# Deferring the opening RMS normalisation of the retention phase behind later projections, and moving some elementwise work from VectorE to GpSimd

A Trainium2 kernel in Tile, reviewed for correctness before it was run.

## The reference

~~~python
import jax, jax.numpy as jnp
from jax import lax
import numpy as np
D_MODEL = 1024
BATCH = 1
SEQ = 1024
DEPTH = 2
DEC_BATCH = 1
DEC_SEQ = 32
PAST_LEN = 256
CHUNK = 64
N_MIXERS = 2
N_RET_LAYERS = (DEPTH + 1) // 2
N_GLA_LAYERS = DEPTH // 2
RET_HEADS = 4
RET_DK = D_MODEL // RET_HEADS
RET_DV = 2 * D_MODEL // RET_HEADS
RET_QK = RET_HEADS * RET_DK
RET_V = RET_HEADS * RET_DV
ROPE_BASE = 10000.0
GLA_HEADS = 4
GLA_DK = D_MODEL // 2 // GLA_HEADS
GLA_DV = D_MODEL // GLA_HEADS
GLA_QK = GLA_HEADS * GLA_DK
GLA_V = GLA_HEADS * GLA_DV
GLA_GATE_RANK = 16
GLA_TAU = 16.0
D_FF = 2816
CONV_W = 3
EPS = 1e-6
kernel_name = "hybrid_retention_gla_convffn_step"
def rmsnorm(x, g):
    xf = x.astype(jnp.float32)
    y = xf * lax.rsqrt(jnp.mean(xf * xf, axis=-1, keepdims=True) + EPS)
    return (y * g.astype(jnp.float32)).astype(x.dtype)
def rotary(x, pos):
    half = x.shape[-1] // 2
    inv = ROPE_BASE ** (-jnp.arange(half, dtype=jnp.float32) / half)
    ang = pos.astype(jnp.float32)[:, None] * inv[None, :]
    cos = jnp.cos(ang)[None, :, None, :]
    sin = jnp.sin(ang)[None, :, None, :]
    x1, x2 = x[..., :half], x[..., half:]
    return jnp.concatenate([x1 * cos - x2 * sin, x1 * sin + x2 * cos], axis=-1)
def run_chunked(step, S0, seqs):
    T = seqs[0].shape[1]
    if T <= CHUNK:
        return step(S0, seqs)
    n = T // CHUNK
    def to_chunks(a):
        return jnp.moveaxis(a.reshape((a.shape[0], n, CHUNK) + a.shape[2:]), 1, 0)
    S, out = lax.scan(step, S0, tuple(to_chunks(a) for a in seqs))
    out = jnp.moveaxis(out, 0, 1)
    return S, out.reshape((out.shape[0], T) + out.shape[3:])
def retention_chunk(S, xs, log_gamma):
    q, k, v = xs
    L = q.shape[1]
    idx = jnp.arange(L, dtype=jnp.float32)
    diff = idx[:, None] - idx[None, :]
    lg = log_gamma[:, None, None]
    decay = jnp.where(diff[None] >= 0.0, jnp.exp(lg * jnp.maximum(diff, 0.0)[None]), 0.0)
    scores = jnp.einsum('bihd,bjhd->bhij', q, k) * decay[None]
    intra = jnp.einsum('bhij,bjhe->bihe', scores, v)
    q_dec = jnp.exp(log_gamma[:, None] * (idx[None, :] + 1.0))
    cross = jnp.einsum('bihd,hi,bhde->bihe', q, q_dec, S)
    k_dec = jnp.exp(log_gamma[:, None] * (L - 1.0 - idx[None, :]))
    S_new = jnp.exp(log_gamma * L)[None, :, None, None] * S + jnp.einsum('bjhd,hj,bjhe->bhde', k, k_dec, v)
    return S_new, intra + cross
def retention_mixer(h, S0, pos, w_in, gn_g, w_out):
    B, T, _ = h.shape
    proj = h @ w_in
    q, k, v, g = jnp.split(proj, [RET_QK, 2 * RET_QK, 2 * RET_QK + RET_V], axis=-1)
    q = rotary(q.astype(jnp.float32).reshape(B, T, RET_HEADS, RET_DK), pos)
    k = rotary(k.astype(jnp.float32).reshape(B, T, RET_HEADS, RET_DK), pos) * (RET_DK ** -0.5)
    v = v.astype(jnp.float32).reshape(B, T, RET_HEADS, RET_DV)
    log_gamma = jnp.log1p(-jnp.exp2(-5.0 - jnp.arange(RET_HEADS, dtype=jnp.float32)))
    step = lambda S, xs: retention_chunk(S, xs, log_gamma)
    S, o = run_chunked(step, S0.astype(jnp.float32), (q, k, v))
    mu = jnp.mean(o, axis=-1, keepdims=True)
    var = jnp.mean(jnp.square(o - mu), axis=-1, keepdims=True)
    o = (o - mu) * lax.rsqrt(var + EPS) * gn_g.astype(jnp.float32)[None, None]
    o = o.reshape(B, T, RET_V).astype(h.dtype)
    return (jax.nn.silu(g) * o) @ w_out, S
def gla_chunk(S, xs):
    q, k, v, lg = xs
    L = q.shape[1]
    b = jnp.cumsum(lg, axis=1)
    causal = jnp.tril(jnp.ones((L, L), dtype=bool))
    expo = b[:, :, None] - b[:, None, :]
    expo = jnp.where(causal[None, :, :, None, None], expo, -jnp.inf)
    A = jnp.einsum('bihd,bjhd,bijhd->bhij', q, k, jnp.exp(expo))
    intra = jnp.einsum('bhij,bjhe->bihe', A, v)
    cross = jnp.einsum('bihd,bhde->bihe', q * jnp.exp(b), S)
    bL = b[:, -1]
    S_new = jnp.exp(bL)[..., None] * S + jnp.einsum('bjhd,bjhe->bhde', k * jnp.exp(bL[:, None] - b), v)
    return S_new, intra + cross
def gla_mixer(h, S0, w_in, w_a2, b_a, norm_g, w_out):
    B, T, _ = h.shape
    proj = h @ w_in
    q, k, v, r, a = jnp.split(proj, [GLA_QK, 2 * GLA_QK, 2 * GLA_QK + GLA_V, 2 * GLA_QK + 2 * GLA_V], axis=-1)
    q = q.astype(jnp.float32).reshape(B, T, GLA_HEADS, GLA_DK)
    k = k.astype(jnp.float32).reshape(B, T, GLA_HEADS, GLA_DK) * (GLA_DK ** -0.5)
    v = v.astype(jnp.float32).reshape(B, T, GLA_HEADS, GLA_DV)
    lg = jax.nn.log_sigmoid((a @ w_a2 + b_a).astype(jnp.float32)) / GLA_TAU
    lg = lg.reshape(B, T, GLA_HEADS, GLA_DK)
    S, o = run_chunked(gla_chunk, S0.astype(jnp.float32), (q, k, v, lg))
    o = o * lax.rsqrt(jnp.mean(o * o, axis=-1, keepdims=True) + EPS) * norm_g.astype(jnp.float32)[None, None]
    o = o.reshape(B, T, GLA_V).astype(h.dtype)
    return (jax.nn.silu(r) * o) @ w_out, S
def conv_ffn(h, conv_state, w_up, conv_w, conv_b, w_down):
    u = h @ w_up
    T = u.shape[1]
    ext = jnp.concatenate([conv_state.astype(u.dtype), u], axis=1)
    c = conv_b + ext[:, 0:T] * conv_w[0]
    for j in range(1, CONV_W):
        c = c + ext[:, j:j + T] * conv_w[j]
    gate, val = jnp.split(c, 2, axis=-1)
    return (jax.nn.silu(gate) * val) @ w_down, ext[:, T:]
def trunk(x, pos, ret_states, gla_states, conv_states,
          norm_mix, norm_ffn, norm_final,
          ret_w_in, ret_gn_g, ret_w_out,
          gla_w_in, gla_w_a2, gla_b_a, gla_norm_g, gla_w_out,
          ffn_w_up, ffn_conv_w, ffn_conv_b, ffn_w_down):
    new_ret, new_gla, new_conv = [], [], []
    for i in range(DEPTH):
        h = rmsnorm(x, norm_mix[i])
        j = i // N_MIXERS
        if i % N_MIXERS == 0:
            y, S = retention_mixer(h, ret_states[j], pos, ret_w_in[j], ret_gn_g[j], ret_w_out[j])
            new_ret.append(S)
        else:
            y, S = gla_mixer(h, gla_states[j], gla_w_in[j], gla_w_a2[j], gla_b_a[j], gla_norm_g[j], gla_w_out[j])
            new_gla.append(S)
        x = x + y
        h = rmsnorm(x, norm_ffn[i])
        y, cs = conv_ffn(h, conv_states[i], ffn_w_up[i], ffn_conv_w[i], ffn_conv_b[i], ffn_w_down[i])
        new_conv.append(cs)
        x = x + y
    return rmsnorm(x, norm_final), jnp.stack(new_ret), jnp.stack(new_gla), jnp.stack(new_conv)
def setup_inputs(seed: int = 0) -> dict:
    key = jax.random.key(seed)
    ks = jax.random.split(key, 24)
    nrm = lambda k, shape, s: jax.random.normal(k, shape, dtype=jnp.float32) * s
    D = D_MODEL
    return {
        "x_prompt": nrm(ks[0], (BATCH, SEQ, D), 1.0),
        "x_sample": nrm(ks[1], (DEC_BATCH, DEC_SEQ, D), 1.0),
        "state_ret": nrm(ks[2], (N_RET_LAYERS, DEC_BATCH, RET_HEADS, RET_DK, RET_DV), 0.5),
        "state_gla": nrm(ks[3], (N_GLA_LAYERS, DEC_BATCH, GLA_HEADS, GLA_DK, GLA_DV), 0.5),
        "cache_conv": nrm(ks[4], (DEPTH, DEC_BATCH, CONV_W - 1, 2 * D_FF), 1.0),
        "norm_mix": 1.0 + nrm(ks[5], (DEPTH, D), 0.02),
        "norm_ffn": 1.0 + nrm(ks[6], (DEPTH, D), 0.02),
        "norm_final": 1.0 + nrm(ks[7], (D,), 0.02),
        "ret_w_in": nrm(ks[8], (N_RET_LAYERS, D, 2 * RET_QK + 2 * RET_V), D ** -0.5),
        "ret_gn_g": 1.0 + nrm(ks[9], (N_RET_LAYERS, RET_HEADS, RET_DV), 0.02),
        "ret_w_out": nrm(ks[10], (N_RET_LAYERS, RET_V, D), RET_V ** -0.5),
        "gla_w_in": nrm(ks[11], (N_GLA_LAYERS, D, 2 * GLA_QK + 2 * GLA_V + GLA_GATE_RANK), D ** -0.5),
        "gla_w_a2": nrm(ks[12], (N_GLA_LAYERS, GLA_GATE_RANK, GLA_QK), GLA_GATE_RANK ** -0.5),
        "gla_b_a": nrm(ks[13], (N_GLA_LAYERS, GLA_QK), 0.01),
        "gla_norm_g": 1.0 + nrm(ks[14], (N_GLA_LAYERS, GLA_HEADS, GLA_DV), 0.02),
        "gla_w_out": nrm(ks[15], (N_GLA_LAYERS, GLA_V, D), GLA_V ** -0.5),
        "ffn_w_up": nrm(ks[16], (DEPTH, D, 2 * D_FF), D ** -0.5),
        "ffn_conv_w": nrm(ks[17], (DEPTH, CONV_W, 2 * D_FF), CONV_W ** -0.5),
        "ffn_conv_b": nrm(ks[18], (DEPTH, 2 * D_FF), 0.01),
        "ffn_w_down": nrm(ks[19], (DEPTH, D_FF, D), D_FF ** -0.5),
    }
def reference(x_prompt, x_sample, state_ret, state_gla, cache_conv,
              norm_mix, norm_ffn, norm_final,
              ret_w_in, ret_gn_g, ret_w_out,
              gla_w_in, gla_w_a2, gla_b_a, gla_norm_g, gla_w_out,
              ffn_w_up, ffn_conv_w, ffn_conv_b, ffn_w_down):
    weights = (norm_mix, norm_ffn, norm_final,
               ret_w_in, ret_gn_g, ret_w_out,
               gla_w_in, gla_w_a2, gla_b_a, gla_norm_g, gla_w_out,
               ffn_w_up, ffn_conv_w, ffn_conv_b, ffn_w_down)
    B = x_prompt.shape[0]
    ret0 = jnp.zeros((N_RET_LAYERS, B, RET_HEADS, RET_DK, RET_DV), jnp.float32)
    gla0 = jnp.zeros((N_GLA_LAYERS, B, GLA_HEADS, GLA_DK, GLA_DV), jnp.float32)
    conv0 = jnp.zeros((DEPTH, B, CONV_W - 1, 2 * D_FF), x_prompt.dtype)
    pos_p = jnp.arange(x_prompt.shape[1], dtype=jnp.int32)
    y_prompt, ret_p, gla_p, conv_p = trunk(x_prompt, pos_p, ret0, gla0, conv0, *weights)
    pos_s = PAST_LEN + jnp.arange(x_sample.shape[1], dtype=jnp.int32)
    y_sample, ret_s, gla_s, conv_s = trunk(x_sample, pos_s, state_ret, state_gla, cache_conv, *weights)
    return (y_prompt, y_sample, ret_p, ret_s, gla_p, gla_s, conv_p, conv_s)
_drawn_inputs = setup_inputs
def setup_inputs(seed=0):
    import zlib
    import numpy as np
    out = dict(_drawn_inputs(seed))
    spreads = {}
    factors = {'norm_final': 2.859,
     'ret_gn_g': 3.52,
     'gla_b_a': 8.0,
     'gla_norm_g': 6.459,
     'ffn_conv_b': 5.482}
    for name, (base, spread) in spreads.items():
        noise = np.random.default_rng([zlib.crc32(name.encode()), seed]).standard_normal(out[name].shape)
        drawn = base * np.exp(spread * noise) if base else spread * noise
        out[name] = __import__('jax').numpy.asarray(drawn.astype(out[name].dtype))
    for name, factor in factors.items():
        out[name] = (out[name] * factor).astype(out[name].dtype)
    return out
~~~

## The kernel before

This version passed the check below.

Parts that the change does not touch are left out, as marked.

~~~python
from contextlib import ExitStack
import numpy as np
import concourse.bass as bass
import concourse.tile as tile
from concourse import mybir
from concourse._compat import with_exitstack
F32 = mybir.dt.float32
F32R = mybir.dt.float32r
U32 = mybir.dt.uint32
AF = mybir.ActivationFunctionType
ALU = mybir.AluOpType
PSUM = bass.MemoryType.PSUM
P = 128
D = 1024
KT = 8
TP = 1024
TS = 32
T = TP + TS
PAST = 256
CH = [(0, 352), (352, 352), (704, 352)]
TH = 264
CQ = [(c * TH, TH) for c in range(4)]
CM = [(0, 384), (384, 384), (768, 288)]
RH, RDK, RDV = 4, 256, 512
GH, GDK, GDV = 4, 128, 256
NF = 22
NUP = 44
EPS = 1e-6
TAU = 16.0
LEVELS = (64, 32, 16, 8, 4, 2, 1)
LOW = (8, 4, 2, 1)
GAMMA = [1.0 - 2.0 ** (-5 - h) for h in range(RH)]
def minors(c):
    c0, n = CM[c]
    out = []
    o = 0
    while o < n:
        ln = min(128, n - o)
        out.append((o, c0 + o, ln))
        o += ln
    return out
@with_exitstack
def trunk_kernel(ctx: ExitStack, tc: tile.TileContext, io):
    nc = tc.nc
    V, S, G, PE = nc.vector, nc.scalar, nc.gpsimd, nc.tensor
    def pool(name, bufs=1, **kw):
        return tc.tile_pool(name=name, bufs=bufs, reuse_waits="tile", **kw)
# ... lines 48 to 51 left out
    def const(name, shape, dt=F32, pl=None):
        t = (pl or cp).tile(shape, dt, tag=name, name=name)
        nc.sync.dma_start(t, io[name])
        return t
    def order(ins, after):
        tc.add_manual_dep(ins.ins, after.ins.name,
# ... lines 58 to 60 left out
    XA = bp.tile([P, 2 * KT * T], F32R, tag="XA", name="XA")
    xh, xl = [XA[:, j * KT * T:(j + 1) * KT * T].rearrange("p (k t) -> p k t", k=KT) for j in range(2)]
    R = bp.tile([P, T], F32, tag="R", name="R")
    rc = bp.tile([P, 12], F32, tag="rc", name="rc")
    gcol = const("gcol", [P, 5, KT])
    ones = cp.tile([P, P], F32, tag="ones", name="ones")
    V.memset(ones, 1.0)
    cnt = [0]
    def uid():
        cnt[0] += 1
        return cnt[0]
    def raw_tile(name):
        return wp.tile([P, D], F32, tag="raw", name=name, bufs=3)
    def w_tile(name):
        return wp.tile([P, D], F32R, tag="w", name=name, bufs=10)
    def load_w(src, dst=None):
        i = uid()
        raw = raw_tile(f"raw{i}")
        nc.sync.dma_start(raw, src)
        hi, lo = dst or (w_tile(f"whi{i}"), w_tile(f"wlo{i}"))
        S.copy(hi, raw)
        V.tensor_tensor(lo, raw, hi.bitcast(F32), op=ALU.subtract)
        return hi, lo
    ahead = {}
    def preload(*keys):
        for k in keys:
            ahead[k] = load_w(io[k[0]][k[1:]])
    def weights(*key):
        return ahead.pop(key) if key in ahead else load_w(io[key[0]][key[1:]])
    def proj(ps, w, c0, n):
        hi, lo = w
        for kt in range(KT):
            k = slice(kt * P, kt * P + P)
            rh = xh[:, kt, c0:c0 + n]
            PE.matmul(ps, hi[:, k], rh, start=kt == 0, stop=False)
            PE.matmul(ps, hi[:, k], xl[:, kt, c0:c0 + n], start=False, stop=False)
            PE.matmul(ps, lo[:, k], rh, start=False, stop=kt == KT - 1)
    def sumsq(ss, kt, src, n, on_dve=False):
        def square(dst):
            if on_dve:
                V.tensor_tensor(dst, src, src, op=ALU.mult)
            else:
                S.activation(dst, src, AF.Square)
        s_ = ss[kt % len(ss)]
        if kt < len(ss):
            square(s_[:, :n])
            if n < 384:
                G.memset(s_[:, n:], 1.0)
        else:
            sq = nps[0].tile([P, 384], F32, tag="sq", name=f"sq{uid()}", bufs=2)
            square(sq[:, :n])
            eng = V if kt % 2 == 0 else G
            eng.tensor_tensor(s_[:, :n], s_[:, :n], sq[:, :n], op=ALU.add)
    def split_x(idx, src, kt, c0, n):
        g = gcol[:, idx, kt:kt + 1]
        S.activation(xh[:, kt, c0:c0 + n], src, AF.Copy, scale=g)
        V.scalar_tensor_tensor(xl[:, kt, c0:c0 + n], src, g, xh[:, kt, c0:c0 + n].bitcast(F32),
                               op0=ALU.mult, op1=ALU.subtract)
    last_r = [None]
    def rms_a(ss, c, ps, again=False, after=None):
# ... lines 121 to 125 left out
        for m in range(3):
            for s_ in ss:
                mm = PE.matmul(ps[:, m:m + 1], s_[:, m * P:m * P + P], ones[:, 0:1],
                               start=s_ is ss[0], stop=s_ is ss[-1])
                if after is not None:
                    order(mm, after)
        tm = nps[0].tile([P, 2, 3], F32, tag="tm", name=f"tm{i}", bufs=2)
        m_, t_ = tm[:, 0], tm[:, 1]
        r_ = rc[:, 3 * c:3 * c + 3]
        V.tensor_scalar(m_, ps[:, 0:3], 1.0 / D, EPS, op0=ALU.mult, op1=ALU.add)
        last_r[0] = S.activation(t_, m_, AF.Sqrt)
        V.reciprocal(r_, t_)
        V.tensor_tensor(t_, r_, r_, op=ALU.mult)
        V.scalar_tensor_tensor(t_, t_, -0.5, m_, op0=ALU.mult, op1=ALU.mult)
        V.scalar_tensor_tensor(r_, t_, 1.5, r_, op0=ALU.add, op1=ALU.mult)
        dg = nps[0].tile([P, 3, P], F32, tag="dg", name=f"dg{i}", bufs=1)
        V.tensor_tensor(dg, ident.unsqueeze(1).to_broadcast([P, 3, P]),
                        r_.unsqueeze(2).to_broadcast([P, 3, P]), op=ALU.mult)
        return dg
    def rms_b(dg, c, ps, copy=True):
        c0, n = CM[c]
        PE.matmul(ps[:, :n], ones, dg.rearrange("p m t -> p (m t)")[:, :n], start=True, stop=True)
        if copy:
            S.copy(R[:, c0:c0 + n], ps[:, :n])
    def new_ss(depth=1):
        return [nps[0].tile([P, 384], F32, tag="ss", name=f"ss{uid()}", bufs=2 * depth) for _ in range(2)]
    def sample_x(pl):
        xs = pl.tile([P, KT, P], F32R, tag="xs", name=f"xs{uid()}")
        for j in range(4):
            S.copy(xs[:, :, j * TS:j * TS + TS], (xh if j < 3 else xl)[:, :, TP:T].bitcast(F32))
        return xs
    def value_rows(ps, w, t0, xs):
        for kt in range(KT):
            hi, lo = w(kt)
            if t0 < TP:
                ah = xh[:, kt, t0:t0 + P]
                PE.matmul(ps, ah, hi, start=kt == 0, stop=False)
                PE.matmul(ps, ah, lo, start=False, stop=False)
                PE.matmul(ps, xl[:, kt, t0:t0 + P], hi, start=False, stop=kt == KT - 1)
                continue
            if kt:
                PE.matmul(ps[:3 * TS], xs[:, kt, 0:3 * TS], lo, start=False, stop=False)
            PE.matmul(ps, xs[:, kt], hi, start=kt == 0, stop=kt == KT - 1)
            if kt == 0:
                PE.matmul(ps[:3 * TS], xs[:, kt, 0:3 * TS], lo, start=False, stop=False)
    def stack_left(dst, src, scale):
        a, b, c, d = [dst[j:j + TS] for j in range(0, P, TS)]
        S.activation(a, src, AF.Copy, scale=scale)
        V.scalar_tensor_tensor(b, src, scale, a.bitcast(F32), op0=ALU.mult, op1=ALU.subtract)
        S.activation(c, src, AF.Copy, scale=scale)
        S.activation(d, src, AF.Copy, scale=scale)
    def stack_v(dst, ps):
        l = slice(2 * TS, 3 * TS)
        S.activation(dst, ps, AF.Copy, scale=rc[:, 8:9])
        V.scalar_tensor_tensor(dst[l], ps[l], rc[l, 8:9], dst[l].bitcast(F32),
                               op0=ALU.mult, op1=ALU.subtract)
    scr_o = [io["scr_or"], io["scr_og"]]
    scr_x = io["scr_x"]
    ident = cp.tile([P, P], F32, tag="ident", name="ident")
# ... lines 185 to 187 left out
    def gla_constants(gp):
        ba = gp.tile([P, GH], F32, tag="ba", name="ba")
        smask = gp.tile([P, 384], F32, tag="smask", name="smask")
        dmask = gp.tile([P, P], F32, tag="dmask", name="dmask")
        lmask = gp.tile([P, 4, P // 2], U32, tag="lmask", name="lmask")
        wa = gp.tile([P, KT, 32], F32R, tag="wa", name="wa")
        w2s = gp.tile([96, GH * GDK], F32R, tag="w2s", name="w2s")
# ... lines 195 to 200 left out
        nc.sync.dma_start(war, io["w_ga"])
        S.copy(wa[:, :, 0:16], war)
        V.tensor_tensor(wa[:, :, 16:32], war, wa[:, :, 0:16].bitcast(F32), op=ALU.subtract)
        w2r = raw_tile("w2r")[:32, :GH * GDK]
        nc.sync.dma_start(w2r, io["w2s"])
        S.copy(w2s[0:32], w2r)
        S.copy(w2s[32:64], w2r)
        V.tensor_tensor(w2s[64:96], w2r, w2s[0:32].bitcast(F32), op=ALU.subtract)
    def retention():
        es = ExitStack()
        pp = es.enter_context(pool("rps", space=PSUM))
        rk = es.enter_context(pool("rk"))
        S.preload_act_table_set("sqrt_and_others")
        def rsm(name):
            return pp.tile([P, 512], F32, tag="sm", name=name, bufs=2)
        def rot_proj(w, c):
            c0, n = CM[c]
            ps = pp.tile([P, 2, 512], F32, tag="pj", name=f"pj{uid()}", bufs=2)
            for d in range(2):
                proj(ps[:, d, :n], w[d], c0, n)
            return ps
        def rot(ps, c, j):
            i = uid()
            c0, n = CM[c]
            tcs = rk.tile([P, 2, 384], F32, tag="tcs", name=f"tc{i}")
            tsn = rk.tile([P, 2, 384], F32, tag="tsn", name=f"ts{i}")
            cb = cos[:, c0:c0 + n].unsqueeze(1).to_broadcast([P, 2, n])
            sb = sin[:, c0:c0 + n].unsqueeze(1).to_broadcast([P, 2, n])
            V.tensor_tensor(tcs[:, :, :n], ps[:, :, :n], cb, op=ALU.mult)
            V.tensor_tensor(tsn[:, :, :n], ps[:, :, :n], sb, op=ALU.mult)
            q = (rp if j else rk).tile([P, 2, 384], F32, tag=f"qk{j}", name=f"qk{i}", bufs=3)
            G.tensor_tensor(q[:, 0, :n], tcs[:, 0, :n], tsn[:, 1, :n], op=ALU.subtract)
            G.tensor_tensor(q[:, 1, :n], tsn[:, 0, :n], tcs[:, 1, :n], op=ALU.add)
            return q
        xs, w01 = [], []
        with pool("x0", bufs=3, side="right") as xp, pool("x0n", side="right") as nps[0]:
            for c, (c0, n) in enumerate(CM):
                xc = xp.tile([P, KT, 384], F32, tag="xc", name=f"xc{c0}")
                step = 2 if c == 0 else 8
                for kt in range(0, KT, step):
                    nc.sync.dma_start(xc[:, kt:kt + step, :n], io["xT"][:, kt:kt + step, c0:c0 + n])
                    if c == 0 and kt in (0, 6):
                        w01.append(load_w(io["w_rqk"][0, kt // 6]))
                xs.append(xc)
            ones_ident()
            cos = const("cos", [P, T], pl=rk)
            sin = const("sin", [P, T], pl=rk)
            rmask = const("rmask", [P, RH, P], pl=rk)
            rcol = const("rcol", [P, RH, 4], pl=rk)
            qs0 = []
            for c, (c0, n) in enumerate(CM):
                ss = new_ss(2)
                for kt in range(KT):
                    split_x(0, xs[c][:, kt, :n], kt, c0, n)
                    sumsq(ss, kt, xs[c][:, kt, :n], n, kt % 2)
                ps = rot_proj(w01, c)
                dg = rms_a(ss, c, pp.tile([P, 512], F32, tag="sm", name=f"pn{uid()}", bufs=2), True)
                rms_b(dg, c, pp.tile([P, 512], F32, tag="sm", name=f"pr{uid()}", bufs=2))
                V.tensor_tensor(cos[:, c0:c0 + n], cos[:, c0:c0 + n], R[:, c0:c0 + n], op=ALU.mult)
                V.tensor_tensor(sin[:, c0:c0 + n], sin[:, c0:c0 + n], R[:, c0:c0 + n], op=ALU.mult)
                qs0.append(rot(ps, c, 0))
        rp = es.enter_context(pool("rp"))
        def rotary(h, j):
            w = [load_w(io["w_rqk"][h, 2 * j + d]) for d in range(2)]
            return [rot(rot_proj(w, c), c, j) for c in range(3)]
        def split_state(st):
            i = uid()
            sh = rp.tile([P, 2, RDV], F32R, tag="Sh", name=f"Sh{i}", bufs=2)
            sl = rp.tile([P, 2, RDV], F32R, tag="Sl", name=f"Sl{i}", bufs=2)
            S.copy(sh, st)
            V.tensor_tensor(sl, st, sh.bitcast(F32), op=ALU.subtract)
            return sh, sl
        xs = sample_x(rp)
        for h in range(RH):
            qs = rotary(h, 0) if h else qs0
            ks = rotary(h, 1)
            wv = [load_w(io["w_rv"][h, t]) for t in range(4)]
# ... lines 278 to 281 left out
            for m in range(9):
                i = uid()
                t0 = m * P
                L = P if m < 8 else TS
# ... lines 286 to 293 left out
                pss = pp.tile([P, 512], F32, tag="sm", name=f"pss{i}", bufs=2)
# ... lines 295 to 297 left out
                pm = rp.tile([P, P], F32, tag="pm", name=f"pm{i}", bufs=2)
                V.tensor_tensor(pm[:L, :L], pss[:L, :L], rmask[:L, h, :L], op=ALU.mult)
                ph = rp.tile([P, P], F32R, tag="ph", name=f"ph{i}", bufs=2)
                if samp:
                    stack_left(ph[:, :L], pm[:L, :L], 1.0)
                else:
                    pl = rp.tile([P, P], F32R, tag="pl", name=f"pl{i}", bufs=2)
                    S.copy(ph, pm)
                    V.tensor_tensor(pl, pm, ph.bitcast(F32), op=ALU.subtract)
                pk = pp.tile([P, 2, P], F32, tag="sm", name=f"pk{i}", bufs=2)
                for d in range(2):
                    PE.transpose(pk[:L, d], kv[:, d, off:off + L], ident)
                kh = rp.tile([P, 2, P], F32R, tag="kh", name=f"kh{i}", bufs=2)
# ... lines 311 to 313 left out
                else:
                    kl = rp.tile([P, 2, P], F32R, tag="kl", name=f"kl{i}", bufs=2)
                    S.activation(kh, pk, AF.Copy, scale=kd)
                    V.scalar_tensor_tensor(kl, pk, kd, kh.bitcast(F32), op0=ALU.mult, op1=ALU.subtract)
                if m == 8:
                    st = s_in
                cross = st is not None
                if cross:
                    sh, sl = split_state(st)
                    qh = rp.tile([P, 2, P], F32R, tag="qh", name=f"qh{i}", bufs=2)
                    ql = rp.tile([P, 2, P], F32R, tag="ql", name=f"ql{i}", bufs=1)
                    S.copy(qh[:, :, :L], qv[:, :, off:off + L])
                    V.tensor_tensor(ql[:, :, :L], qv[:, :, off:off + L], qh[:, :, :L].bitcast(F32),
                                    op=ALU.subtract)
                psv = pp.tile([P, RDV], F32, tag="v", name=f"psv{i}")
                def wpart(kt):
                    e = slice((kt % 2) * RDV, (kt % 2) * RDV + RDV)
                    return [w[:, e] for w in wv[kt // 2]]
                value_rows(psv, wpart, t0, xs)
                if norm is not None:
                    norm(rsm)
                vh = rp.tile([P, RDV], F32R, tag="vh", name=f"vh{i}", bufs=2)
                if samp:
                    stack_v(vh, psv)
                else:
                    vl = rp.tile([P, RDV], F32R, tag="vl", name=f"vl{i}", bufs=2)
# ... lines 340 to 342 left out
                po = pp.tile([P, RDV], F32, tag="out", name=f"po{i}")
# ... lines 344 to 348 left out
                pu = pp.tile([P, 2, RDV], F32, tag="pj", name=f"pu{i}", bufs=2)
                if samp:
                    PE.matmul(po[:L], ph[:, :L], vh, start=False, stop=True)
                    for d in range(2):
                        PE.matmul(pu[:, d], kh[:, d], vh, start=True, stop=True)
                else:
                    PE.matmul(po, ph, vh, start=not cross, stop=False)
                    PE.matmul(po, pl, vh, start=False, stop=False)
                    PE.matmul(po, ph, vl, start=False, stop=True)
                    for d in range(2):
                        PE.matmul(pu[:, d], kh[:, d], vh, start=True, stop=False)
                        PE.matmul(pu[:, d], kl[:, d], vh, start=False, stop=False)
                        PE.matmul(pu[:, d], kh[:, d], vl, start=False, stop=True)
                sn = rp.tile([P, 2, RDV], F32, tag="S", name=f"Sn{i}", bufs=2)
                if cross:
                    V.scalar_tensor_tensor(sn, st, float(GAMMA[h] ** L), pu, op0=ALU.mult, op1=ALU.add)
                else:
                    S.copy(sn, pu)
                st = sn
                if m >= 7:
                    dst = io["o_ret_p"] if m == 7 else io["o_ret_s"]
                    nc.sync.dma_start(dst[h].rearrange("(d p) e -> p d e", p=P), sn)
                bs = rp.tile([P, 6], F32, tag="bs", name=f"bs{i}", bufs=2)
                mv = rp.tile([P, 2], F32, tag="mv", name=f"mv{i}", bufs=2)
                ab = rp.tile([P, 4], F32, tag="ab", name=f"ab{i}", bufs=2)
                V.bn_stats(bs[:L], po[:L])
                V.bn_aggr(mv[:L], bs[:L])
                V.tensor_scalar(ab[:L, 0:1], mv[:L, 1:2], rcol[:L, h, 3:4], EPS,
                                op0=ALU.mult, op1=ALU.add)
                S.activation(ab[:L, 1:2], ab[:L, 0:1], AF.Sqrt)
                V.reciprocal(ab[:L, 1:2], ab[:L, 1:2])
# ... lines 380 to 385 left out
                else:
                    on = rp.tile([P, RDV], F32, tag="on", name=f"on{i}", bufs=2)
                S.activation(on[:L, :RDV], po[:L], AF.Identity, scale=ab[:L, 2:3], bias=ab[:L, 3:4])
                def norm(sm, i=i, on=on, L=L, t0=t0, h=h, end=end):
# ... lines 390 to 394 left out
                    else:
                        ot = rp.tile([P, 4, P], F32, tag="ot", name=f"ot{i}", bufs=2)
                    S.copy(ot[:, :, :L], pt[:, :, :L])
                    nc.sync.dma_start(scr_o[0][4 * h:4 * h + 4, :, t0:t0 + L].rearrange("e p t -> p e t"),
                                      ot[:, :, :L])
            if h < RH - 1:
                norm(rsm)
        tails.append(norm)
        es.close()
    def gla(closers):
        ba, smask, dmask, lmask, wa, w2s = gk
        es = ExitStack()
        g1 = es.enter_context(pool("g1"))
        pp = es.enter_context(pool("gps", space=PSUM))
        def t384(pl, tag, dt=F32, bufs=2, w=384):
            return pl.tile([P, w], dt, tag=tag, name=f"{tag}_{uid()}", bufs=bufs)
# ... lines 411 to 448 left out
        def weigh(h, c, bqk):
            b, q, k = bqk
            c0, n = CM[c]
            X = {}
# ... lines 453 to 475 left out
            eL = g2.tile([P, 3], F32, tag="eL", name=f"eL{uid()}", bufs=2)
# ... lines 477 to 484 left out
        def scores(h, c, w):
# ... lines 486 to 488 left out
            pa = pp.tile([P, 3, P], F32, tag="lv", name=f"pa{uid()}", bufs=2)
# ... lines 490 to 497 left out
            A = t384(g1, "A", bufs=1)
# ... lines 499 to 502 left out
            for li, s in enumerate(LOW):
                pl = pp.tile([P, 3, P], F32, tag="lv", name=f"pl{uid()}", bufs=2)
# ... lines 505 to 508 left out
                for m0, m1, L in groups:
                    M, B = m1 - m0, L // (2 * s)
# ... lines 511 to 515 left out
            pkt = pp.tile([P, 3, P], F32, tag="lv", name=f"pkt{uid()}", bufs=2)
# ... lines 517 to 534 left out
        def mix(h, c, u):
# ... lines 536 to 547 left out
            else:
                oraw = g2.tile([P, 3, GDV], F32, tag="oraw", name=f"oraw{uid()}", bufs=2)
            ss = g2.tile([P, 3, 4], F32, tag="gss", name=f"gss{uid()}", bufs=2)
            vs = {}
            def split_state(st, tag):
                sh = g2.tile([P, GDV], F32R, tag=f"gSh{tag}", name=f"gSh{uid()}", bufs=1 if tag else 2)
                sl = g2.tile([P, GDV], F32R, tag=f"gSl{tag}", name=f"gSl{uid()}", bufs=1)
# ... lines 555 to 557 left out
            if c == 2:
                st = g2.tile([P, GDV], F32, tag="gSi", name=f"gS{uid()}")
                nc.sync.dma_start(st, io["state_gla"][h])
                s_in = st, *split_state(st, "i")
            def value(mi):
                o, t0, L = mins[mi]
                m = t0 // P
                pv = pp.tile([P, GDV], F32, tag="v", name=f"pv{uid()}", bufs=2)
# ... lines 566 to 569 left out
                vh = g2.tile([P, GDV], F32R, tag="vh", name=f"vh{uid()}", bufs=3)
# ... lines 571 to 574 left out
                vl = g2.tile([P, GDV], F32R, tag="vl", name=f"vl{uid()}", bufs=3)
# ... lines 576 to 579 left out
            def attend(mi):
# ... lines 581 to 587 left out
                pu = pp.tile([P, GDV], F32, tag="ou", name=f"ouu{uid()}", bufs=2)
# ... lines 589 to 594 left out
                sn = g2.tile([P, GDV], F32, tag="gS", name=f"gS{uid()}", bufs=2)
# ... lines 596 to 603 left out
                po = pp.tile([P, GDV], F32, tag="ou", name=f"ou{uid()}", bufs=2)
# ... lines 605 to 644 left out
        asb = g1.tile([96, T], F32R, tag="asb", name="asb")
        p00 = qk_products(0, 0)
        def lv(name):
            return pp.tile([P, 3, P], F32, tag="lv", name=f"{name}{uid()}", bufs=2).rearrange("p m t -> p (m t)")
        run_tails(lv)
        table = S.preload_act_table_set("natural_log_exp_and_others")
        order(table, last_r[0])
        def expln(*a, **kw):
            order(S.activation(*a, **kw), table)
        for f in closers:
            f()
        g2 = es.enter_context(pool("g2", side="right"))
        q00 = qk_out(0, p00)
        def gates_in(c):
            c0, n = CM[c]
            ps = pp.tile([P, 512], F32, tag="pj", name=f"pa{c0}", bufs=2)
            for kt in range(KT):
                PE.matmul(ps[:32, :n], wa[:, kt], xh[:, kt, c0:c0 + n], start=kt == 0, stop=False)
                PE.matmul(ps[:32, :n], wa[:, kt], xl[:, kt, c0:c0 + n], start=False, stop=kt == KT - 1)
            ar = g1.tile([32, GH * GDK], F32, tag="asr", name=f"asr{c0}")
            V.tensor_tensor(ar[:, :n], ps[:32, :n], R[:32, c0:c0 + n], op=ALU.mult)
            S.copy(asb[0:32, c0:c0 + n], ar[:, :n])
            S.copy(asb[64:96, c0:c0 + n], ar[:, :n])
            V.tensor_tensor(asb[32:64, c0:c0 + n], ar[:, :n], asb[0:32, c0:c0 + n].bitcast(F32),
                            op=ALU.subtract)
# ... lines 670 to 674 left out
        w = weigh(*units[0], (b00, *q00))
        xs = sample_x(g2)
        store = None
        for i, u in enumerate(units):
# ... lines 679 to 684 left out
            if store:
                store[1](lv, lambda: t384(g2, "ot"))
            store = mix(*u, sc)
            if nxt:
                w = weigh(*nxt, p)
        store[0]()
        tails.append(lambda sm: store[1](sm, lambda: w_tile(f"ot{uid()}").bitcast(F32)))
        es.close()
    scr_h = io["scr_h"]
# ... lines 694 to 700 left out
    class Down:
# ... lines 702 to 705 left out
        def early(self, kt):
# ... lines 707 to 709 left out
            h = w_tile(f"hs{uid()}")
            S.copy(h[:, :n], hr)
            V.tensor_tensor(h[:, 512:512 + n], hr, h[:, :n].bitcast(F32), op=ALU.subtract)
            self.ops[0, kt] = load_w(self.wsrc(kt)), (h, h[:, 512:])
        def load(self, c, kt):
            if (c, kt) in self.ops:
                return
            c0, n = self.chunks[c]
            if kt not in self.keep:
                w = load_w(self.wsrc(kt))
            else:
                if kt not in self.kept:
                    self.kept[kt] = load_w(self.wsrc(kt), self.room("kw"))
                w = self.kept[kt]
            hr = self.room("hr")[:, :n]
            nc.sync.dma_start(hr, self.hsrc(kt)[:, c0:c0 + n])
            hh, hl = self.room("hh"), self.room("hl")
            S.copy(hh[:, :n], hr)
            V.tensor_tensor(hl[:, :n], hr, hh[:, :n].bitcast(F32), op=ALU.subtract)
            self.ops[c, kt] = w, (hh, hl)
        def run(self, room, evict, norm_a, norm_b, done, nxt=()):
# ... lines 731 to 733 left out
            for c, (c0, n) in enumerate(self.chunks):
                xr = room("xr")[:, :KT * n].rearrange("p (k t) -> p k t", k=KT)
                nc.sync.dma_start(xr, self.res[:, :, c0:c0 + n])
                prev, ss = ss, new_ss()
                kts = list(range(nk))
                if c:
                    kts = list(keep) + [k for k in kts if k not in keep]
                J = self.hold
                ps, dg = {}, [None]
                def mm(i, nt):
                    if nt not in ps:
                        ps[nt] = sm("pd")
                    k = slice(nt * P, nt * P + P)
# ... lines 747 to 751 left out
                for i, kt in enumerate(kts):
                    self.load(c, kt)
                    if c == len(self.chunks) - 1 and i == nk - 3:
                        preload(*nxt)
                    if prev is None or i > J:
                        for nt in range(KT):
                            mm(i, nt)
                            if i == nk - 1:
                                evict(c, nt, xr[:, nt], ps[nt][:, :n], ss)
                        later(todo, 3 if nk > 8 else 6)
                        continue
                    if i < J:
                        for nt in range(KT - 1):
                            mm(i, nt)
                        if i == J - 2:
                            dg[0] = norm_a(c - 1, prev)
                        elif i == J - 1:
                            norm_b(c - 1, dg[0])
                    else:
                        for nt in (0, 1, 2):
                            mm(i, nt)
                        for k in range(J):
                            mm(k, KT - 1)
                        for nt in range(3, KT):
                            mm(i, nt)
                        todo.extend(done(c - 1, last))
                last = xr
            return ss, todo, xr
    ORD = (1, 2, 6, 5, 7, 4, 3)
    FIRST = {(0, 1): (1, 2, 5, 6, 7, 4, 3), (1, 0): (1, 2, 6, 4, 5, 7, 3)}
    def x_room(XB):
        sz = 8 * TH
        rooms = [XA[:, o * sz:(o + 1) * sz] for o in range(8)] + [XB[:, o * sz:(o + 1) * sz] for o in range(6)]
        rooms = [r.rearrange("p (j k t) -> p j k t", j=2, k=4) for r in rooms]
        return [dict(zip(ORD, rooms[7 * s:7 * s + 7])) for s in range(2)]
    def x_sums(X, x1, x2):
        lo, hi = slice(0, 4), slice(4, 8)
        b11, b21, b12, b22 = x1[:, lo], x1[:, hi], x2 and x2[:, lo], x2 and x2[:, hi]
        def split(o, v):
            def run():
                S.copy(X[o][:, 0], v)
                V.tensor_tensor(X[o][:, 1], v, X[o][:, 0].bitcast(F32), op=ALU.subtract)
            return run
        def minus(d, a, b):
            return lambda: V.tensor_tensor(d, a, b, op=ALU.subtract)
        if x2 is None:
            return [split(1, b11), split(2, b21)]
        return ([minus(b12, b12, b11), split(5, b12)],
                [split(3, b22), minus(b22, b22, b12), split(6, b22),
                 minus(b11, b22, b11), split(7, b11), minus(b21, b22, b21), split(4, b21)])
    def ffn_up(l, X, todo, fc, sm, early, after):
        cw, cc, cst, room = fc
        W, U, unit = {}, {}, {}
        def weight_sums(f):
            rg, rv = raw_tile(f"rg{uid()}"), raw_tile(f"rv{uid()}")
            nc.sync.dma_start(rg, io["w_up"][l, f])
            nc.sync.dma_start(rv, io["w_up"][l, NF + f])
            a, b = slice(0, 512), slice(512, 1024)
            def split(src, name):
                h, l_ = w_tile(f"{name}h{uid()}"), w_tile(f"{name}l{uid()}")
                S.copy(h, src)
                V.tensor_tensor(l_, src, h.bitcast(F32), op=ALU.subtract)
                return h, l_
            g = split(rg, "wg")
            V.tensor_tensor(rv[:, a], rv[:, a], rv[:, b], op=ALU.add)
            V.tensor_tensor(rg[:, a], rv[:, a], rg[:, a], op=ALU.subtract)
            V.tensor_tensor(rg[:, b], rg[:, b], rg[:, a], op=ALU.subtract)
            v = w_tile(f"wv{uid()}")
            S.copy(v[:, a], rv[:, b])
            V.tensor_tensor(v[:, b], rv[:, b], v[:, a].bitcast(F32), op=ALU.subtract)
            V.tensor_tensor(rv[:, b], rv[:, b], rg[:, a], op=ALU.subtract)
            s2 = split(rg, "ws")
            s1 = split(rv, "wt")
            W[f] = {1: (g[0][:, a], g[1][:, a]), 2: (g[0][:, b], g[1][:, b]),
                    6: (s2[0][:, a], s2[1][:, a]), 3: (s2[0][:, b], s2[1][:, b]),
                    5: (s1[0][:, a], s1[1][:, a]), 7: (s1[0][:, b], s1[1][:, b]),
                    4: (v[:, a], v[:, b])}
        def put(f, j, s, half, op, t, b):
            u = U[f][:, j]
            t0 = (2 * s + half) * TH
            parts = [(2 + t0, 0, TH)] if t0 + TH <= TP else [(2 + t0, 0, TP - t0), (TP + 4, TP - t0, TS)]
            for d, o, n in parts:
                V.tensor_tensor(u[:, d:d + n], t[:, o:o + n], b[:, o:o + n], op=op)
        def snap(b):
            t = room("sn")
            S.copy(t, b)
            return t
        def product(f, s, i, after):
            m = FIRST.get((f, s), ORD)[i]
            if i == 0:
# ... lines 842 to 848 left out
            bank = {1: "a", 6: "a", 7: "a", 2: "b", 4: "b", 5: "c", 3: "c"}[m]
            if bank not in d:
                d[bank] = sm("pu")
            ps = d[bank][:, :TH]
            wh, wl = W[f][m]
            x = X[s][m]
            for kt in range(4):
                k = slice(kt * P, kt * P + P)
                mm = PE.matmul(ps, wh[:, k], x[:, 0, kt], start=m in (1, 2, 4, 5) and kt == 0, stop=False,
                               skip_group_check=True)
                if after is not None and kt == 0:
                    order(mm, after)
                PE.matmul(ps, wh[:, k], x[:, 1, kt], start=False, stop=False, skip_group_check=True)
                mm = PE.matmul(ps, wl[:, k], x[:, 0, kt], start=False, stop=kt == 3, skip_group_check=True)
            if m == 1:
                d[1] = snap(ps)
            elif m == 2:
                put(f, 0, s, 0, ALU.add, d[1], ps)
            elif m == 6:
                d[2] = snap(ps)
            elif m == 7:
                d[3] = snap(ps)
                put(f, 1, s, 1, ALU.add, d[3], d["c"])
                if 4 in d:
                    put(f, 1, s, 0, ALU.subtract, d[3], d["b"])
            elif m == 4:
                d[4] = True
                if 3 in d:
                    put(f, 1, s, 0, ALU.subtract, d[3], ps)
            elif m == 3:
                put(f, 0, s, 1, ALU.add, d[2], ps)
                del unit[f, s]
            return mm
        def conv(f):
            u, c = U.pop(f), room("c").rearrange("p (j t) -> p j t", j=2)
            for j in range(2):
# ... lines 885 to 888 left out
                S.activation(cj, uj[:, 2:T + 4], AF.Identity, scale=cw[:, nt, 2:3], bias=cw[:, nt, 3:4])
                V.scalar_tensor_tensor(cj, uj[:, 1:T + 3], cw[:, nt, 1:2], cj, op0=ALU.mult, op1=ALU.add)
                V.scalar_tensor_tensor(cj, uj[:, 0:T + 2], cw[:, nt, 0:1], cj, op0=ALU.mult, op1=ALU.add)
                if j == 0:
                    S.activation(cj, cj, AF.Silu)
# ... lines 894 to 900 left out
        for n, (_, s, k) in enumerate(sorted(seq)):
# ... lines 902 to 904 left out
            if s == 0 and f == NF - 1 and i in (3, 6):
                early(i // 6)
            mm = product(f, s, i, after)
            after = None
            if n == 3:
                todo.pop(0)(mm)
            if n == 6:
                todo.pop(0)(mm)
                later(todo, len(todo))
            if s == 1 and i == 6:
                conv(f)
        nc.sync.dma_start(io["o_conv"][l], cst)
    def second(l, scr, wg, wo, gncol, ntile, nxt):
# ... lines 918 to 921 left out
        fp = es.enter_context(pool(f"f{l}", side="right"))
        pp = es.enter_context(pool(f"pps{l}", space=PSUM))
        def sm(name):
            return pp.tile([P, 512], F32, tag="ps", name=f"{name}{uid()}", bufs=8)
        gn = fp.tile([P, ntile], F32, tag="gn", name=f"gn{l}")
        nc.sync.dma_start(gn, gncol)
        cw = fp.tile([P, NUP, 4], F32, tag="cw", name=f"cw{l}")
        nc.sync.dma_start(cw, io["convp"][l])
        cc = fp.tile([P, NUP, 2], F32, tag="cc", name=f"cc{l}")
        nc.sync.dma_start(cc, io["cache"][l])
        cst = fp.tile([P, NUP, 4], F32, tag="cst", name=f"cst{l}")
        ear = ExitStack()
        AR = ear.enter_context(pool(f"ar{l}", side="right")).tile([P, 10408], F32, tag="AR", name=f"AR{l}")
# ... lines 935 to 945 left out
        for f in range(ntile):
# ... lines 947 to 949 left out
            for c, (c0, n) in enumerate(CH):
                ps = sm("pg")
                proj(ps[:, :n], w, c0, n)
                V.tensor_tensor(sg[:, c0:c0 + n], ps[:, :n], R[:, c0:c0 + n], op=ALU.mult)
            run_tails(sm)
            S.activation(sg, sg, AF.Silu)
            V.scalar_tensor_tensor(sg, o, gn[:, f:f + 1], sg, op0=ALU.mult, op1=ALU.mult)
            nc.sync.dma_start(scr[f], sg)
        down = Down(NF, lambda k: io["w_down"][l, k], lambda k: scr_h[k], CM, scr_x, sm, range(6, 9), 3)
        with pool(f"xb{l}") as xbp:
            XB = xbp.tile([P, 48 * TH], F32R, tag="XB", name=f"XB{l}")
            X = x_room(XB)
# ... lines 962 to 967 left out
            def evict(c, nt, a, ps, ss):
# ... lines 969 to 971 left out
                nc.sync.dma_start(scr_x[:, nt, c0:c0 + n], a)
            def norm_a(c, ss, after=None):
                return rms_a(ss, c, sm("pn"), after=after)
            def norm_b(c, dg, after=None):
                c0, n = CQ[c]
                ps = sm("pr")
# ... lines 978 to 1000 left out
            dg = [None]
            def stats(after):
                dg[0] = norm_a(3, ss, after)
            todo = [stats, lambda after: norm_b(3, dg[0], after)] + done(3, xr)
            uroom = rooms(u=(AR, [16 * TH, 8288], 2 * (T + 4)), sn=ring(6344, TH, 6), c=ring(0, 2 * (T + 2), 1))
            ffn_up(l, X, todo, (cw, cc, cst, uroom), sm, down.early, d1.last_mm)
        def second_room(dp):
            rest = rooms(xr=ring(0, KT * 384, 2), hr=ring(6344, 384, 3), sq=ring(7496, 384, 6))
            def room(name):
                if name == "kw":
                    v = dp.tile([P, 2, D], F32R, tag="kw", name=f"kw{uid()}", bufs=3)
                    return v[:, 0], v[:, 1]
                if name in ("hh", "hl"):
                    return dp.tile([P, 384], F32R, tag=name, name=f"{name}{uid()}", bufs=6)
# ... lines 1015 to 1042 left out
    def final_phase(down, room, sm):
# ... lines 1044 to 1056 left out
        squares = []
        def norm_b(c, dg):
            rms_b(dg, c, sm("pr"))
        def scale(c, xr, kt, row):
# ... lines 1061 to 1149 left out
_OUTS = {
# ... lines 1151 to 1157 left out
_SCRATCH = {"scr_or": (16, P, T), "scr_og": (8, P, T), "scr_h": (NF, P, T), "scr_x": (P, KT, T)}
def kernel(**inputs):
# ... lines 1160 to 1164 left out
    for name, a in arrays.items():
        io[name] = nc.dram_tensor(name, a.shape, mybir.dt.from_np(a.dtype), kind="ExternalInput").ap()
    for name, shape in _OUTS.items():
        io[name] = nc.dram_tensor(name, shape, F32, kind="ExternalOutput").ap()
    for name, shape in _SCRATCH.items():
        io[name] = nc.dram_tensor(name, shape, F32, kind="Internal").ap()
# ... lines 1171 to 1186 left out
~~~

## The change

The opening phase used to stop after each token chunk for its RMS statistics before rotating that chunk's query projection. Now each chunk's raw projection is copied to SBUF. Its statistics matmuls are ordered behind the next chunk's first projection half, and the broadcast, table scaling and rotation behind the second half, so TensorE stays fed. The last chunk's normalisation is to ride on the first rotary projection of the head loop. Some squares, input differences and early weight sums also move to GpSimd to unload VectorE.

~~~diff
--- before.py
+++ after.py
@@ -93,13 +93,14 @@
             k = slice(kt * P, kt * P + P)
             rh = xh[:, kt, c0:c0 + n]
             PE.matmul(ps, hi[:, k], rh, start=kt == 0, stop=False)
             PE.matmul(ps, hi[:, k], xl[:, kt, c0:c0 + n], start=False, stop=False)
-            PE.matmul(ps, lo[:, k], rh, start=False, stop=kt == KT - 1)
-    def sumsq(ss, kt, src, n, on_dve=False):
+            mm = PE.matmul(ps, lo[:, k], rh, start=False, stop=kt == KT - 1)
+        return mm
+    def sumsq(ss, kt, src, n, on_pool=False):
         def square(dst):
-            if on_dve:
-                V.tensor_tensor(dst, src, src, op=ALU.mult)
+            if on_pool:
+                G.tensor_tensor(dst, src, src, op=ALU.mult)
             else:
                 S.activation(dst, src, AF.Square)
         s_ = ss[kt % len(ss)]
         if kt < len(ss):
@@ -143,11 +144,12 @@
                         r_.unsqueeze(2).to_broadcast([P, 3, P]), op=ALU.mult)
         return dg
     def rms_b(dg, c, ps, copy=True):
         c0, n = CM[c]
-        PE.matmul(ps[:, :n], ones, dg.rearrange("p m t -> p (m t)")[:, :n], start=True, stop=True)
+        mm = PE.matmul(ps[:, :n], ones, dg.rearrange("p m t -> p (m t)")[:, :n], start=True, stop=True)
         if copy:
             S.copy(R[:, c0:c0 + n], ps[:, :n])
+        return mm
     def new_ss(depth=1):
         return [nps[0].tile([P, 384], F32, tag="ss", name=f"ss{uid()}", bufs=2 * depth) for _ in range(2)]
     def sample_x(pl):
         xs = pl.tile([P, KT, P], F32R, tag="xs", name=f"xs{uid()}")
@@ -212,13 +214,15 @@
         rk = es.enter_context(pool("rk"))
         S.preload_act_table_set("sqrt_and_others")
         def rsm(name):
             return pp.tile([P, 512], F32, tag="sm", name=name, bufs=2)
-        def rot_proj(w, c):
+        def rot_proj(w, c, last_norm=False):
             c0, n = CM[c]
             ps = pp.tile([P, 2, 512], F32, tag="pj", name=f"pj{uid()}", bufs=2)
             for d in range(2):
-                proj(ps[:, d, :n], w[d], c0, n)
+                mm = proj(ps[:, d, :n], w[d], c0, n)
+                if last_norm:
+                    (norm_last if d else norm_first)(2, mm)
             return ps
         def rot(ps, c, j):
             i = uid()
             c0, n = CM[c]
@@ -247,23 +251,40 @@
             sin = const("sin", [P, T], pl=rk)
             rmask = const("rmask", [P, RH, P], pl=rk)
             rcol = const("rcol", [P, RH, 4], pl=rk)
             qs0 = []
+            stage = {}
+            def norm_first(c, after):
+                stage[c] = rms_a(stage[c], c, rsm(f"pn{uid()}"), True, after)
+            def norm_last(c, after):
+                c0, n = CM[c]
+                order(rms_b(stage[c], c, rsm(f"pr{uid()}")), after)
+                V.tensor_tensor(cos[:, c0:c0 + n], cos[:, c0:c0 + n], R[:, c0:c0 + n], op=ALU.mult)
+                V.tensor_tensor(sin[:, c0:c0 + n], sin[:, c0:c0 + n], R[:, c0:c0 + n], op=ALU.mult)
+                qs0[c] = rot(qs0[c], c, 0)
             for c, (c0, n) in enumerate(CM):
-                ss = new_ss(2)
+                stage[c] = new_ss(2)
                 for kt in range(KT):
                     split_x(0, xs[c][:, kt, :n], kt, c0, n)
-                    sumsq(ss, kt, xs[c][:, kt, :n], n, kt % 2)
-                ps = rot_proj(w01, c)
-                dg = rms_a(ss, c, pp.tile([P, 512], F32, tag="sm", name=f"pn{uid()}", bufs=2), True)
-                rms_b(dg, c, pp.tile([P, 512], F32, tag="sm", name=f"pr{uid()}", bufs=2))
-                V.tensor_tensor(cos[:, c0:c0 + n], cos[:, c0:c0 + n], R[:, c0:c0 + n], op=ALU.mult)
-                V.tensor_tensor(sin[:, c0:c0 + n], sin[:, c0:c0 + n], R[:, c0:c0 + n], op=ALU.mult)
-                qs0.append(rot(ps, c, 0))
+                    sumsq(stage[c], kt, xs[c][:, kt, :n], n, kt % 2)
+                ps = pp.tile([P, 2, 512], F32, tag="pj", name=f"pj{uid()}", bufs=2)
+                mm = proj(ps[:, 0, :n], w01[0], c0, n)
+                if c:
+                    norm_first(c - 1, mm)
+                mm = proj(ps[:, 1, :n], w01[1], c0, n)
+                q = rk.tile([P, 2, 384], F32, tag="qk0", name=f"qk{uid()}", bufs=3)
+                S.copy(q[:, :, :n], ps[:, :, :n])
+                qs0.append(q)
+                if c:
+                    norm_last(c - 1, mm)
         rp = es.enter_context(pool("rp"))
         def rotary(h, j):
             w = [load_w(io["w_rqk"][h, 2 * j + d]) for d in range(2)]
-            return [rot(rot_proj(w, c), c, j) for c in range(3)]
+            out = []
+            for c in range(3):
+                ps = rot_proj(w, c, not (h or j or c))
+                out.append(rot(ps, c, j))
+            return out
         def split_state(st):
             i = uid()
             sh = rp.tile([P, 2, RDV], F32R, tag="Sh", name=f"Sh{i}", bufs=2)
             sl = rp.tile([P, 2, RDV], F32R, tag="Sl", name=f"Sl{i}", bufs=2)
@@ -791,15 +812,15 @@
             def run():
                 S.copy(X[o][:, 0], v)
                 V.tensor_tensor(X[o][:, 1], v, X[o][:, 0].bitcast(F32), op=ALU.subtract)
             return run
-        def minus(d, a, b):
-            return lambda: V.tensor_tensor(d, a, b, op=ALU.subtract)
+        def minus(d, a, b, eng=V):
+            return lambda: eng.tensor_tensor(d, a, b, op=ALU.subtract)
         if x2 is None:
             return [split(1, b11), split(2, b21)]
         return ([minus(b12, b12, b11), split(5, b12)],
-                [split(3, b22), minus(b22, b22, b12), split(6, b22),
-                 minus(b11, b22, b11), split(7, b11), minus(b21, b22, b21), split(4, b21)])
+                [split(3, b22), minus(b22, b22, b12), minus(b21, b22, b21, G), split(6, b22),
+                 minus(b11, b22, b11), split(7, b11), split(4, b21)])
     def ffn_up(l, X, todo, fc, sm, early, after):
         cw, cc, cst, room = fc
         W, U, unit = {}, {}, {}
         def weight_sums(f):
@@ -812,15 +833,16 @@
                 S.copy(h, src)
                 V.tensor_tensor(l_, src, h.bitcast(F32), op=ALU.subtract)
                 return h, l_
             g = split(rg, "wg")
-            V.tensor_tensor(rv[:, a], rv[:, a], rv[:, b], op=ALU.add)
-            V.tensor_tensor(rg[:, a], rv[:, a], rg[:, a], op=ALU.subtract)
-            V.tensor_tensor(rg[:, b], rg[:, b], rg[:, a], op=ALU.subtract)
+            E = G if f < 2 else V
+            E.tensor_tensor(rv[:, a], rv[:, a], rv[:, b], op=ALU.add)
+            E.tensor_tensor(rg[:, a], rv[:, a], rg[:, a], op=ALU.subtract)
+            E.tensor_tensor(rg[:, b], rg[:, b], rg[:, a], op=ALU.subtract)
             v = w_tile(f"wv{uid()}")
             S.copy(v[:, a], rv[:, b])
             V.tensor_tensor(v[:, b], rv[:, b], v[:, a].bitcast(F32), op=ALU.subtract)
-            V.tensor_tensor(rv[:, b], rv[:, b], rg[:, a], op=ALU.subtract)
+            E.tensor_tensor(rv[:, b], rv[:, b], rg[:, a], op=ALU.subtract)
             s2 = split(rg, "ws")
             s1 = split(rv, "wt")
             W[f] = {1: (g[0][:, a], g[1][:, a]), 2: (g[0][:, b], g[1][:, b]),
                     6: (s2[0][:, a], s2[1][:, a]), 3: (s2[0][:, b], s2[1][:, b]),
~~~

## The check

The check is the build for the chip, then a run in the instruction-level simulator with its race detector on. The run must end, and the outputs must be finite and agree with the reference within bounds. The ways it can end:

A. it passes
B. a data race: two accesses to the same memory (SBUF, PSUM or DRAM) that nothing orders, a PSUM bank conflict among them
C. a semaphore race: a wait that different increments can meet, or an increment or clear that is not ordered with a wait and can change what the wait sees
D. deadlock or hang: instructions wait on each other for ever, whether the build finds the cycle, the simulator stops, or the run times out
E. NaN or inf turns up in an output or on the way
F. wrong values: finite, but they differ from the reference by more than the check allows
G. a read of memory that was never written or still holds another tile's data, or an access out of bounds
H. the build refuses the kernel: no space, an operand or instruction that the hardware rules do not allow, or a check of the builder such as low-precision accumulation
I. the chip stops the program with an error

## The review, before the run

**Coverage of the deferred norm (least trust).** Each chunk needs `norm_first` and `norm_last` exactly once.

- In the opening loop, `if c: norm_first(c - 1, mm)` and `if c: norm_last(c - 1, mm)` give chunk 0 on trip c=1 and chunk 1 on trip c=2. Chunk 2 is left over.
- Its only other call site is `rot_proj`, under `last_norm`, which `rotary` passes as `not (h or j or c)`. That needs h=0, j=0, c=0.
- The head loop has `qs = rotary(h, 0) if h else qs0` and `ks = rotary(h, 1)`. At h=0 only j=1 is called, so the flag is `not (0 or 1 or 0)`, which is False. At h of 1 or more it is False as well.
- The flag is therefore never True, and chunk 2 is never normalised.

**What stays undone.**
- `rc[:, 6:9]` is unwritten, because `r_ = rc[:, 3 * c:3 * c + 3]` runs only for c=0 and c=1.
- `R[:, 768:1056]` is unwritten.
- cos and sin keep their unscaled values over columns 768 to 1055.
- `qs0[2]` stays the raw, unrotated projection.

**First consumer.** The raw query and the unscaled tables are finite, so scores at m=6 are wrong but finite. The value path divides out the norm per token row. `stack_v` visibly reads `rc[:, 8:9]` for the sample rows at m=8. The omitted scaling for full tiles presumably reads column m, so m=6 of head 0 would already hit column 6.

`rc` comes from a long-lived pool, and the only earlier writes to it are columns 0 to 5. Later phases do write columns 6 to 8, but only after these reads. The simulator's fill for unwritten memory is NaN, so `vh` becomes NaN. It spreads through `po` and `pu` into the state and `o_ret_s`, and into `o_ret_p` if column 6 is used as presumed. Later, `V.tensor_tensor(sg[:, c0:c0 + n], ps[:, :n], R[:, c0:c0 + n], op=ALU.mult)` would read unwritten R too.

`rc` comes from a long-lived pool and shares its slot with no other tile, so this is not a stale read of another tile. It should surface as a non-finite value. A direct never-written diagnostic is the alternative.

Correcting only the guard would expose a second problem. `rms_a` takes `tm` and `dg` from `nps[0]`, whose `with` block ends before `rotary` runs.

**Slots for `qk0`, bufs=3.** Old q0, old q1 and rotated q0 fill three. Old q0 is free after its `tsn` multiply, so q2 fits. Rotated q1 then takes old q1's slot. No cycle.

**`ss`, bufs=4.** Stages 0 and 1 hold four. `norm_first(0)` is issued before stage 2's first write and frees two. Safe.

**PSUM.** `pj` is 2 banks × 2, `sm` 2, `v` 1, `out` 1, eight in all. Each `pj` tile of the opening loop is drained by `S.copy(q[:, :, :n], ps[:, :, :n])`. Safe.

**Manual order.** `order(mm, after)` in `rms_a`, and the one on `rms_b`'s matmul, both point back to an earlier PE matmul. No cycle and no semaphore written by hand.

**GpSimd moves.** The Trainium skill's PSUM page says GpSimd cannot reach PSUM. The squares at this call read `xs[c]`, the weight sums use `raw` tiles and `minus(..., G)` uses the x room, all SBUF. The in-place `rv` and `rg` updates keep their order through tracked dependencies. Safe.

**`x_sums` order.** `minus(b21, b22, b21, G)` still follows the update of b22 and precedes `split(4, b21)`. The list still has seven entries. Safe.

**Shapes.** `rot` now takes a [P,2,384] SBUF tile in place of a [P,2,512] PSUM tile and slices `:n` in both cases. `rp` is evaluated only when j is nonzero, so its late assignment does no harm.

Chances: A 2, B 2, C 1, D 2, E 60, F 4, G 26, H 2, I 1.

Forecast: E.

## The result

The version read memory that it had not written, or went out of bounds.

~~~text
RuntimeError: Attempt to read data for sbuf tensor rc_66 (id: 8) accessed memory that's uninitialized
~~~

## The repair

A later version passed the same check. Against the failing version:

~~~diff
--- before.py
+++ after.py
@@ -270,26 +270,24 @@
                 mm = proj(ps[:, 0, :n], w01[0], c0, n)
                 if c:
                     norm_first(c - 1, mm)
                 mm = proj(ps[:, 1, :n], w01[1], c0, n)
                 q = rk.tile([P, 2, 384], F32, tag="qk0", name=f"qk{uid()}", bufs=3)
                 S.copy(q[:, :, :n], ps[:, :, :n])
                 qs0.append(q)
                 if c:
                     norm_last(c - 1, mm)
+            wk = [load_w(io["w_rqk"][0, 2 + d]) for d in range(2)]
+            ahead_k = [(wk, rot_proj(wk, 0, True))]
         rp = es.enter_context(pool("rp"))
         def rotary(h, j):
-            w = [load_w(io["w_rqk"][h, 2 * j + d]) for d in range(2)]
-            out = []
-            for c in range(3):
-                ps = rot_proj(w, c, not (h or j or c))
-                out.append(rot(ps, c, j))
-            return out
+            w, ps = ahead_k.pop(0) if h == 0 else ([load_w(io["w_rqk"][h, 2 * j + d]) for d in range(2)], None)
+            return [rot(ps if ps and c == 0 else rot_proj(w, c), c, j) for c in range(3)]
         def split_state(st):
             i = uid()
             sh = rp.tile([P, 2, RDV], F32R, tag="Sh", name=f"Sh{i}", bufs=2)
             sl = rp.tile([P, 2, RDV], F32R, tag="Sl", name=f"Sl{i}", bufs=2)
             S.copy(sh, st)
             V.tensor_tensor(sl, st, sh.bitcast(F32), op=ALU.subtract)
             return sh, sl
         xs = sample_x(rp)
         for h in range(RH):
~~~

## Why

**The fault.** The change removed the inline normalisation from the opening loop. In its place each chunk `c` needs one `norm_first(c, …)` and one `norm_last(c, …)`. The loop makes these calls for chunk `c - 1` under `if c:`, so trip c=1 serves chunk 0 and trip c=2 serves chunk 1. Chunk 2 has no following trip.

Its only other route is `(norm_last if d else norm_first)(2, mm)` in `rot_proj`, guarded by `last_norm`. `rotary` passes `not (h or j or c)`, which is true only for h=0, j=0, c=0. The head loop calls `qs = rotary(h, 0) if h else qs0`, so at h=0 the j=0 call is skipped. The remaining call at h=0 is `rotary(h, 1)`, where `not (0 or 1 or 0)` is False. For every larger h the flag is False too. The guard is never true, and chunk 2 is never normalised.

**From there to the message.** `rc` is a [P, 12] tile. `rms_a` writes `r_ = rc[:, 3 * c:3 * c + 3]`. Chunks 0 and 1 fill columns 0 to 5, and columns 6 to 8 stay unwritten. `CM[2]` is (768, 288), so these columns belong to token tiles m=6, 7 and 8.

In `stack_v`, `S.activation(dst, ps, AF.Copy, scale=rc[:, 8:9])` reads column 8 for the sample tile. The tool reports an uninitialised read of `rc_66`, which agrees with this.

The message gives neither column nor instruction. The value scaling for full tiles lies in lines left out. Whether the first bad read was column 6 at m=6, column 8 at m=8, or another left-out use is therefore not settled.

Three more results of the same omission stood beside it, none of them named by the tool. `R[:, 768:1056]` was unwritten, cos and sin were unscaled in those columns, and `qs0[2]` was still the raw projection.

**The repair.** Two lines do the work: `wk = [load_w(io["w_rqk"][0, 2 + d]) for d in range(2)]` and `ahead_k = [(wk, rot_proj(wk, 0, True))]`. They run the first key projection of head 0 with the flag literally True. `norm_first(2, mm)` and `norm_last(2, mm)` are then both called. These write `rc[:, 6:9]` and `R`, scale the tables and rotate `qs0[2]`.

Both lines stand inside the `with` block that owns `nps[0]`, from which `rms_a` takes `tm` and `dg`. In the failing version the call site in `rotary` lay after that block. Correcting only the condition would have asked a closed pool for tiles. What that would have done is not run.

The rewritten `rotary` pops the saved weights and PSUM tile at h=0, so that projection is not done twice. It belongs to the cure only in that sense.

This cures the fault and does not merely silence the check, since the missing work is done and the later version agrees with the reference. A memset of `rc` would have hidden this read and left the work undone (not run).

The moves to GpSimd in `sumsq`, `x_sums` and `weight_sums` are untouched by the repair and are present in the passing version. They play no part.

## On a chip

Yes, it would do harm: nothing would compute the opening scales for tokens 768 to 1055, so whatever bytes lay in `rc` and `R` would be used, and chunk 2 of head 0's queries would go in unrotated, giving wrong outputs and states. This rests on the code alone; nothing shown says what those SBUF bytes would hold or that a chip would report it.

## The review in hindsight

The review named the cause exactly but chose another letter. Its deciding step was right: it enumerated the calls to `rotary` at h=0 and evaluated `not (0 or 1 or 0)` instead of trusting the guard. It then listed `rc[:, 6:9]` as unwritten and quoted the read of `rc[:, 8:9]`, which fits the tile the tool named.

The step that went wrong is "this is not a stale read of another tile. It should surface as a non-finite value." Ruling out a stale tile disposed of one part of case G. Another part, memory never written, was what the review had just shown.

It assumed without checking that the NaN fill would be let through the read and be met only downstream. The read of unwritten bytes comes before any NaN can stand in `vh`, so a check made at the read ends the run first, as it did here. The review did give G 26 and mentioned "a direct never-written diagnostic" as the alternative.

Its warning about the closed `nps[0]` pool was sound reading of the code, and the repair places the call inside that block.

## What to carry to other kernels

When work for trip c is deferred to trip c+1, write out which call serves each index, and find the call that serves the last one. Evaluate its guard against the arguments its callers really pass, including calls skipped by a conditional such as `rotary(h, 0) if h else qs0`. Check also that the deferred call still lies inside the scope of the pools it allocates from. When an operand is found never written, allow for the simulator reporting the read itself, as it did here, before any NaN reaches an output.
